# A change to a kernel

A Trainium2 kernel in Tile for eight cores. Each change is traced through the code before it is run; then its result is given, and at the end why.

## The inputs

From the reference program:

~~~python
D_MODEL = 1024
BATCH = 1
SEQ = 1024
DEPTH = 1
N_META = 16
HEAD_DIM = 64
ATTN_HEADS = (D_MODEL // 2) // HEAD_DIM
KV_HEADS = 2
GQA_GROUP = ATTN_HEADS // KV_HEADS
ATTN_WIDTH = ATTN_HEADS * HEAD_DIM
KV_WIDTH = KV_HEADS * HEAD_DIM
LRU_WIDTH = D_MODEL // 2
LRU_BLOCKS = 8
LRU_BLOCK = LRU_WIDTH // LRU_BLOCKS
LRU_C = 8.0
CONV_WIDTH = 4
WINDOW = 128
BLOCK = 128
PAD = BLOCK - N_META
MIX_WIDTH = ATTN_WIDTH + LRU_WIDTH
IN_WIDTH = ATTN_WIDTH + 2 * KV_WIDTH + 2 * LRU_WIDTH
D_FF = 4 * D_MODEL
EPS = 1e-6
NEG = -1e30
kernel_name = "hymba_griffin_swa_sink_hybrid"
_drawn_inputs = setup_float32
def setup_float32(seed: int = 0) -> dict:
    key = jax.random.key(0)
    ks = jax.random.split(key, 20)
    f32 = jnp.float32
    def nrm(k, shape, scale):
        return jax.random.normal(k, shape, f32) * scale
    u = jax.random.uniform(ks[10], (DEPTH, LRU_WIDTH), f32, 0.9, 0.999)
    a0 = u ** (1.0 / LRU_C)
    lru_lambda = jnp.log(a0) - jnp.log1p(-a0)
    return {
        "x": nrm(ks[0], (BATCH, SEQ, D_MODEL), 1.0),
        "meta_tokens": nrm(ks[1], (N_META, D_MODEL), 1.0),
        "g_pre_mix": 1.0 + nrm(ks[2], (DEPTH, D_MODEL), 0.05),
        "w_in": nrm(ks[3], (DEPTH, D_MODEL, IN_WIDTH), D_MODEL ** -0.5),
        "conv_w": nrm(ks[4], (DEPTH, CONV_WIDTH, LRU_WIDTH), CONV_WIDTH ** -0.5),
        "conv_b": nrm(ks[5], (DEPTH, LRU_WIDTH), 0.01),
        "w_a": nrm(ks[6], (DEPTH, LRU_BLOCKS, LRU_BLOCK, LRU_BLOCK), LRU_BLOCK ** -0.5),
        "b_a": nrm(ks[7], (DEPTH, LRU_WIDTH), 0.01),
        "w_x": nrm(ks[8], (DEPTH, LRU_BLOCKS, LRU_BLOCK, LRU_BLOCK), LRU_BLOCK ** -0.5),
        "b_x": nrm(ks[9], (DEPTH, LRU_WIDTH), 0.01),
        "lru_lambda": lru_lambda,
        "attn_sinks": nrm(ks[11], (DEPTH, ATTN_HEADS), 0.5),
        "w_out": nrm(ks[12], (DEPTH, MIX_WIDTH, D_MODEL), MIX_WIDTH ** -0.5),
        "g_post_mix": 1.0 + nrm(ks[13], (DEPTH, D_MODEL), 0.05),
        "g_pre_ffn": 1.0 + nrm(ks[14], (DEPTH, D_MODEL), 0.05),
        "w_ff1": nrm(ks[15], (DEPTH, D_MODEL, D_FF), D_MODEL ** -0.5),
        "w_ff2": nrm(ks[16], (DEPTH, D_FF, D_MODEL), D_FF ** -0.5),
        "g_post_ffn": 1.0 + nrm(ks[17], (DEPTH, D_MODEL), 0.05),
    }
def setup_float32(seed=0):
    import zlib
    import numpy as np
    out = dict(_drawn_inputs(seed))
    spreads = {}
    factors = {'b_a': 33.567, 'b_x': 25.66, 'attn_sinks': 8.0}
    for name, (base, spread) in spreads.items():
        noise = np.random.default_rng([zlib.crc32(name.encode()), seed]).standard_normal(out[name].shape)
        drawn = base * np.exp(spread * noise) if base else spread * noise
        out[name] = __import__('jax').numpy.asarray(drawn.astype(out[name].dtype))
    for name, factor in factors.items():
        out[name] = (out[name] * factor).astype(out[name].dtype)
    return out
def setup_inputs():
    return {k: jnp.asarray(v).astype(jnp.bfloat16) for k, v in setup_float32(0).items()}
~~~

## The kernel

This version passes the check below. Lines that stand in the diff are not repeated here, as marked.

~~~python
import concourse.bass as bass
import concourse.tile as tile
from concourse import mybir
from concourse.libnrt import (
    CoreAddress,
    get_dma_mask_from_physical,
    logical_to_physical_core_id,
)
from concourse.masks import make_identity
BF = mybir.dt.bfloat16
F32 = mybir.dt.float32
ACT = mybir.ActivationFunctionType
OP = mybir.AluOpType
AX = mybir.AxisListType
POOL = mybir.EngineType.Pool
SP = mybir.EngineType.SP
N_ARMS = 512
GROUP = [list(range(8))]
NEG = -1e30
EPS = 1e-6
def input_shard_spec():
    return {
        "conv_w": (None, None, "hbm"),
        "conv_b": (None, "hbm"),
        "w_a": (None, "hbm", None, None),
        "b_a": (None, "hbm"),
        "w_x": (None, "hbm", None, None),
        "b_x": (None, "hbm"),
        "lru_lambda": (None, "hbm"),
        "attn_sinks": (None, "hbm"),
        "w_ff1": (None, None, "hbm"),
        "w_ff2": (None, "hbm", None),
    }
def _route(arm, r):
    base = arm.logical - arm.logical % 8
    me = logical_to_physical_core_id(arm.logical, arm.node_id_4)
    to = logical_to_physical_core_id(base + r, arm.node_id_4)
    c = CoreAddress.from_physical(to)
    return dict(
        pid=c.pnc,
        routing_id=c.rid,
        dma_engine_mask=get_dma_mask_from_physical(me, to),
    )
def _n_engines(arm, src, dst):
    base = arm.logical - arm.logical % 8
    s = logical_to_physical_core_id(base + src, arm.node_id_4)
    d = logical_to_physical_core_id(base + dst, arm.node_id_4)
    return bin(get_dma_mask_from_physical(s, d)).count("1")
def kernel(tc, ins, outs):
    nc = tc.nc
    with (
        tc.sbuf_pool(name="const", bufs=1) as const,
        tc.sbuf_pool(name="work", bufs=2) as work,
        tc.psum_pool(name="psum", bufs=1) as psum,
    ):
        _body(tc, nc, ins, outs, const, work, psum)
def _body(tc, nc, ins, outs, const, work, psum):
    out = outs[0][0]
# ... lines 59 to 68 stand in the diff
    orx = [const.tile([128, 3, 1024], BF, name=f"orx{w}") for w in range(2)]
    xo = [const.tile([128, 1024], BF, name=f"xo{w}") for w in range(2)]
    xh = [const.tile([128, 1024], BF, name=f"xh{w}") for w in range(2)]
    w_xr = const.tile([128, 8, 256], BF, name="w_xr")
    w_yr = const.tile([128, 8, 256], BF, name="w_yr")
    w_q = const.tile([128, 8, 256], BF, name="w_q")
    w_k = const.tile([128, 8, 128], BF, name="w_k")
    w_v = const.tile([128, 8, 64], BF, name="w_v")
    wo = const.tile([128, 4, 1024], BF, name="wo")
    ff1 = [const.tile([128, 8, 512], BF, name=f"ff1_{i}") for i in range(4)]
    ff2 = [const.tile([128, 4, 1024], BF, name=f"ff2_{i}") for i in range(4)]
    mask = [const.tile([128, 256], BF, name=f"mask{w}") for w in range(2)]
    before = const.tile([128, 8], F32, name="before")
# ... lines 82 to 88 stand in the diff
    wab = const.tile([128, 2, 128], BF, name="wab")
    wxb = const.tile([128, 2, 128], BF, name="wxb")
    gom = const.tile([128, 1024], BF, name="gom")
    gof = const.tile([128, 1024], BF, name="gof")
    nc.vector.memset(wab[:], 0.0)
# ... lines 94 to 111 stand in the diff
    with tc.manual_schedule(engines={SP}):
        for arm in tc.SwitchCoreId([SP], n=N_ARMS):
            r = arm.logical % 8
            g, p = r // 2, r % 2
            for w in range(2):
                b = w * 4 + g
                nc.sync.dma_start(out=xo[w][:], in_=x_in[b * 128 : b * 128 + 128, :])
                if b == 0:
                    nc.sync.dma_start(out=xh[0][112:128, :], in_=ins["meta_tokens"][:, :])
                else:
                    nc.sync.dma_start(out=xh[w][:], in_=x_in[b * 128 - 128 : b * 128, :])
                if w == 0:
                    nc.sync.dma_start(out=w_xr[:], in_=w_in[:, :, 768 + p * 256 : 1024 + p * 256])
                    nc.sync.dma_start(out=w_k[:, :, 0:64], in_=w_in[:, :, 512 + p * 64 : 576 + p * 64])
                    nc.sync.dma_start(out=w_v[:], in_=w_in[:, :, 640 + p * 64 : 704 + p * 64])
                    nc.sync.dma_start(out=w_q[:], in_=w_in[:, :, p * 256 : 256 + p * 256])
                    nc.sync.dma_start(out=w_yr[:], in_=w_in[:, :, 1280 + p * 256 : 1536 + p * 256])
            for half in range(2):
                lo = half * 512 + p * 256
                nc.sync.dma_start(
                    out=wo[:, 2 * half : 2 * half + 2, :],
                    in_=w_out[lo : lo + 256, :].rearrange("(k p) d -> p k d", p=128),
                )
        nc.sync.dma_start(out=gom[:], in_=ins["g_post_mix"][0:1, :].to_broadcast([128, 1024]))
        for i in range(4):
            nc.sync.dma_start(out=ff1[i][:], in_=w1[:, :, i * 512 : i * 512 + 512])
# ... lines 138 to 185 stand in the diff
        )
        nmask = const.tile([128, 8], F32, name="nmask")
        nc.vector.tensor_scalar(
            out=nmask[:], in0=before[:], scalar1=-1.0, scalar2=1.0, op0=OP.mult, op1=OP.add
        )
        nmates = const.tile([128, 8], F32, name="nmates")
# ... lines 192 to 208 stand in the diff
        n = a.shape[1]
        e = work.tile([128, n], F32, name=f"e_{name}", tag=f"e{n}", bufs=4)
        if b is None:
            nc.vector.tensor_scalar(out=e[:], in0=a, scalar1=1024 * EPS, scalar2=None, op0=OP.add)
        else:
            nc.vector.tensor_scalar(
                out=e[:], in0=a, scalar1=b, scalar2=1024 * EPS, op0=OP.add, op1=OP.add
            )
# ... lines 217 to 229 stand in the diff
        sems=12,
    ) as cc:
        s_ag, s_mix, s_f, s_out = (
            cc.sems[0:2], (cc.sems[2:4], cc.sems[4:6]), (cc.sems[6:8], cc.sems[8:10]), cc.sems[10:12]
        )
        def swap(dst, src, sem):
            for arm in tc.SwitchCoreId([POOL], n=N_ARMS):
                cc.remote_dma(dst[:], src[:], remote_sem=sem, **_route(arm, arm.logical % 8 ^ 1))
            cc.wait_inc(sem, 16, acquire=[dst[:]], expected_ns=1200)
        carry = [None, None]
        hres = [None, None]
        h2t = [None, None]
        r2s = [None, None]
        def pair_norm(zs, scale, rx, sems, gain, res, dst, name):
            ss = work.tile([128, 2], F32, name=f"ssp_{name}", tag="ssp")
            vg = []
# ... lines 246 to 259 stand in the diff
                sumsq(nc.scalar, mix[:], ss[:, d : d + 1], f"p{d}{name}")
                mg = work.tile([128, 512], BF, name=f"mg{d}_{name}", tag=f"mg{d}", bufs=1)
                nc.vector.tensor_tensor(out=mg[:], in0=mix[:], in1=gain[:, cols], op=OP.mult)
                vg.append(mg)
            r = rstd32(ss[:, 0:1], ss[:, 1:2], name)
            r32 = work.tile([128, 1], F32, name=f"r32_{name}", tag="r32")
            nc.vector.tensor_scalar(out=r32[:], in0=r[:], scalar1=32.0, scalar2=None, op0=OP.mult)
            for d in range(2):
                cols = slice(d * 512, d * 512 + 512)
# ... lines 269 to 303 stand in the diff
                    nc.tensor.matmul(
                        zcv[:, t, :], diag[:, t, j, :], xr[:, t, j : j + 144], start=j == 0, stop=j == 3
                    )
            xc = work.tile([128, 2, 144], BF, name=f"xc_{n}", tag="xc")
            for t in range(2):
                nc.vector.tensor_scalar(
                    out=xc[:, t, :], in0=zcv[:, t, :], scalar1=cbf[:, t : t + 1], scalar2=None, op0=OP.add
# ... lines 311 to 317 stand in the diff
                    nc.tensor.matmul(
                        zgv[:, t, :], bias[0:1, t * 128 : t * 128 + 128], ones[:], start=False, stop=True
                    )
                tt = work.tile([128, 2, 144], F32, name=f"th{what}_{n}", tag=f"th{what}", bufs=1)
                nc.scalar.activation(tt[:], zgv, ACT.Tanh, scale=0.5)
                th.append(tt)
            thr, thi = th
            ylog = work.tile([128, 2, 144], F32, name=f"ylog_{n}", tag="ylog", bufs=1)
            for t in range(2):
                nc.vector.tensor_scalar(
# ... lines 328 to 343 stand in the diff
            )
            a1 = work.tile([128, 2, 144], F32, name=f"a1_{n}", tag="a1", bufs=1)
            nc.vector.scalar_tensor_tensor(
                out=a1[:], in0=a[:], scalar=1.0, in1=ic[:], op0=OP.add, op1=OP.mult
            )
            u = work.tile([128, 2, 144], F32, name=f"u_{n}", tag="u")
            nc.vector.scalar_tensor_tensor(
                out=u[:], in0=root[:], scalar=0.5, in1=a1[:], op0=OP.mult, op1=OP.mult
            )
            hl = work.tile([128, 2, 144], F32, name=f"hl_{n}", tag="hl", bufs=1)
            for t in range(2):
                nc.vector.tensor_tensor_scan(
                    hl[:, t, :], a[:, t, :], u[:, t, :], 0.0, op0=OP.mult, op1=OP.add
                )
            nc.vector.tensor_copy(ex[:, :, 1], hl[:, :, 127])
            inc = cc.remote_dma_broadcast_einops(
                ag[w][:], ex[:].rearrange("p t e -> p (t e)"), remote_sem=s_ag[w], repeat="R p f -> S p R f"
            )
            cc.wait_inc(s_ag[w], inc, acquire=[ag[w][:]])
            def fold(keep, skip, init, name):
                av = ag[w][:, :, 0:4:2]
                hv = ag[w][:, :, 1:4:2]
                kb = keep[:].unsqueeze(2).to_broadcast([128, 8, 2])
                sb = skip[:].unsqueeze(2).to_broadcast([128, 8, 2])
                am = work.tile([128, 8, 2], F32, name=f"am_{name}", tag="am")
                hm = work.tile([128, 8, 2], F32, name=f"hm_{name}", tag="hm")
                nc.vector.tensor_tensor(out=am[:], in0=av, in1=kb, op=OP.mult)
                nc.vector.tensor_tensor(out=hm[:], in0=hv, in1=kb, op=OP.mult)
                nc.vector.tensor_tensor(out=am[:], in0=am[:], in1=sb, op=OP.add)
                st = work.tile([128, 2, 8], F32, name=f"st_{name}", tag=f"st_{name}", bufs=1)
                for t in range(2):
                    nc.vector.tensor_tensor_scan(
                        st[:, t, :], am[:, :, t], hm[:, :, t],
# ... lines 377 to 391 stand in the diff
            yin = work.tile([128, 256], F32, name=f"yin_{n}", tag="yin", bufs=1)
            nc.vector.scalar_tensor_tensor(
                out=yin[:], in0=ysq[:], scalar=0.7978845608028654, in1=zyv, op0=OP.add, op1=OP.mult
            )
            nc.scalar.activation(yin[:], yin[:], ACT.Tanh)
            gy = work.tile([128, 2, 128], F32, name=f"gy_{n}", tag="gy")
            nc.vector.scalar_tensor_tensor(
                out=gy[:].rearrange("p t c -> p (t c)"), in0=yin[:], scalar=1.0, in1=zyv,
                op0=OP.add, op1=OP.mult,
            )
            cum = work.tile([128, 2, 144], F32, name=f"cum_{n}", tag="cum", bufs=1)
            for t in range(2):
                nc.vector.tensor_tensor_scan(
                    cum[:, t, :], a[:, t, :], zero[:], 1.0, op0=OP.mult, op1=OP.add
                )
            g1 = work.tile([128, 2, 128], F32, name=f"g1_{n}", tag="g1")
            nc.vector.scalar_tensor_tensor(
                out=g1[:], in0=hl[:, :, 16:144], scalar=0.5, in1=gy[:], op0=OP.mult, op1=OP.mult
            )
            g2 = work.tile([128, 2, 128], F32, name=f"g2_{n}", tag="g2")
# ... lines 412 to 444 stand in the diff
                    nc.tensor.matmul(o, qt[rows, j, :], kt[rows, :], start=True, stop=False)
                    nc.tensor.matmul(o, ident[:], mask[w][:], start=False, stop=True)
                nc.vector.tensor_reduce(
                    out=rm[:, 2 * i : 2 * i + 2], in_=s[:].rearrange("p (j c) -> p j c", j=2),
# ... lines 449 to 460 stand in the diff
            nc.scalar.activation(es[:], sm[:], ACT.Exp)
            den = work.tile([128, 4], F32, name=f"den_{n}", tag="den")
            pr = work.tile([128, 4, 256], BF, name=f"pr_{n}", tag="pr", bufs=1)
            for h in range(4):
                nc.scalar.activation(
                    pr[:, h, :], sc[h // 2][:, h % 2 * 256 : h % 2 * 256 + 256], ACT.Exp,
                    bias=nm[:, h : h + 1], scale=0.125, accum_out=den[:, h : h + 1],
                )
            nc.vector.tensor_tensor(out=den[:], in0=den[:], in1=es[:], op=OP.add)
            rd = work.tile([128, 4], F32, name=f"rd_{n}", tag="rd")
            nc.vector.reciprocal(out=rd[:], in_=den[:])
            for h in range(4):
# ... lines 473 to 519 stand in the diff
            r2 = const.tile([128, 1], F32, name=f"r2_{n}")
            nc.vector.tensor_scalar(
                out=r2[:], in0=rr[:], scalar1=rr[:], scalar2=1024.0, op0=OP.mult, op1=OP.mult
            )
            r2s[w] = r2
            if w == 0:
                carry[0] = fold(mates, nmates, None, "all")
        def ffn(w):
# ... lines 528 to 538 stand in the diff
                nc.scalar.activation(rl[:], z[:], ACT.Relu)
# ... lines 540 to 554 stand in the diff
                r_ = arm.logical % 8
                g, p = r_ // 2, r_ % 2
                if r_ == 0:
                    nc.sync.dma_start(out=out[w * 512 : w * 512 + 128, :], in_=fin[:])
                    total = sum(_n_engines(arm, s, 0) for s in range(2, 8))
                    cc.wait_inc(s_out[w], total, acquire=[orx[w][:]])
                    nc.sync.dma_start(
                        out=out[w * 512 + 128 : w * 512 + 512, :].rearrange("(g p) d -> p g d", p=128),
                        in_=orx[w][:],
                    )
                elif g:
                    rows = slice(p * 64, p * 64 + 64)
# ... lines 567 to 573 stand in the diff
~~~

## The check

Each version is built for the chip and then run in the instruction-level simulator with its race detector on. The run must end, and the outputs must be finite and agree with the reference within bounds. A version can fail by a data race, a semaphore race, a deadlock, NaN or inf, wrong values, a read of memory that it has not written, or a refusal by the build. The simulator fills memory that was never written with NaN and refuses most reads of bytes that still belong to an earlier tile. Tile gives a tile its slot at its first write; tiles of one tag take their slots in the order in which the code first writes them, while other ready work may be reordered; a deadlock over slots is found when the kernel is built.

## Change 1, to the kernel above

~~~diff
--- before.py
+++ after.py
@@ -59,10 +59,10 @@
     x_in = ins["x"][0]
     w_in = ins["w_in"][0].rearrange("(k p) c -> p k c", p=128)
     w_out = ins["w_out"][0]
-    def ps(name):
-        return psum.tile([128, 512], F32, name=name, tag="g", bufs=3)
-    def acc(name):
-        return psum.tile([128, 512], F32, name=name, tag="acc", bufs=3)
+    def ps(name, w, shape=(128, 512), dtype=F32):
+        return psum.tile(list(shape), dtype, name=name, tag=f"g{w}", bufs=3 - w)
+    def acc(name, n):
+        return psum.tile([128, n], F32, name=name, tag="acc", bufs=3)
     ag = [const.tile([128, 8, 4], F32, name=f"ag{w}") for w in range(2)]
     mrx = [[const.tile([128, 512], BF, name=f"mrx{w}{d}") for d in range(2)] for w in range(2)]
     frx = [[const.tile([128, 512], BF, name=f"frx{w}{d}") for d in range(2)] for w in range(2)]
@@ -82,7 +82,13 @@
     mates = const.tile([128, 8], F32, name="mates")
     ident = const.tile([128, 128], BF, name="ident")
     make_identity(nc, ident[:])
-    vec = const.tile([28, 128], BF, name="vec")
+    warm = const.tile([128, 2], F32, name="warm")
+    nc.vector.memset(warm[:], 0.0)
+    nc.scalar.activation(warm[:], warm[:], ACT.Softplus)
+    vec = const.tile([20, 128], BF, name="vec")
+    vec2 = const.tile([8, 128], BF, name="vec2")
+    wa = const.tile([128, 2, 64], BF, name="wa")
+    wx = const.tile([128, 2, 64], BF, name="wx")
     ba = const.tile([1, 256], BF, name="ba")
     bx = const.tile([1, 256], BF, name="bx")
     sink = const.tile([128, 4], BF, name="sink")
@@ -94,18 +100,16 @@
     nc.vector.memset(wxb[:], 0.0)
     ld = nc.scalar.dma_start
     ld(out=vec[0:8, :], in_=ins["g_pre_mix"][0].rearrange("(k p) -> k p", p=128))
-    ld(out=vec[16:18, :], in_=ins["lru_lambda"][0].rearrange("(t p) -> t p", p=128))
-    ld(out=vec[18:26, :], in_=ins["conv_w"][0].rearrange("w (t p) -> (w t) p", p=128))
-    ld(out=vec[26:28, :], in_=ins["conv_b"][0].rearrange("(t p) -> t p", p=128))
-    ld(out=vec[8:16, :], in_=ins["g_pre_ffn"][0].rearrange("(k p) -> k p", p=128))
+    ld(out=vec[8:10, :], in_=ins["lru_lambda"][0].rearrange("(t p) -> t p", p=128))
+    ld(out=vec[10:18, :], in_=ins["conv_w"][0].rearrange("w (t p) -> (w t) p", p=128))
+    ld(out=vec[18:20, :], in_=ins["conv_b"][0].rearrange("(t p) -> t p", p=128))
     ld2 = nc.gpsimd.dma_start
-    for dst, src in ((wab, "w_a"), (wxb, "w_x")):
-        blocks = ins[src][0].rearrange("(t i) c d -> i c t d", i=2)
-        for i in range(2):
-            ld2(out=dst[i * 64 : i * 64 + 64, :, i * 64 : i * 64 + 64], in_=blocks[i])
+    ld2(out=wa[:], in_=ins["w_a"][0].rearrange("(t i) c d -> (i c) t d", i=2))
+    ld2(out=wx[:], in_=ins["w_x"][0].rearrange("(t i) c d -> (i c) t d", i=2))
     ld2(out=ba[:], in_=ins["b_a"][:, :])
     ld2(out=bx[:], in_=ins["b_x"][:, :])
     ld2(out=sink[:], in_=ins["attn_sinks"][0:1, :].to_broadcast([128, 4]))
+    ld2(out=vec2[:], in_=ins["g_pre_ffn"][0].rearrange("(k p) -> k p", p=128))
     w1 = ins["w_ff1"][0].rearrange("(k p) f -> p k f", p=128)
     w2 = ins["w_ff2"][0].rearrange("(k p) d -> p k d", p=128)
     nc.vector.memset(xh[0][0:112, :], 0.0)
@@ -138,48 +142,59 @@
         for i in range(4):
             nc.sync.dma_start(out=ff2[i][:], in_=w2[:, i * 4 : i * 4 + 4, :])
         nc.sync.dma_start(out=gof[:], in_=ins["g_post_ffn"][0:1, :].to_broadcast([128, 1024]))
-    nc.gpsimd.memset(before[:], 0.0)
-    nc.gpsimd.memset(mates[:], 0.0)
-    nc.gpsimd.memset(mask[0][:], 0.0)
-    nc.gpsimd.affine_select(
-        out=mask[0][:, 0:128], in_=mask[0][:, 0:128], compare_op=OP.is_gt,
-        fill=NEG, base=0, pattern=[[1, 128]], channel_multiplier=-1,
-    )
-    nc.gpsimd.affine_select(
-        out=mask[0][:, 128:256], in_=mask[0][:, 128:256], compare_op=OP.is_ge,
-        fill=NEG, base=0, pattern=[[-1, 128]], channel_multiplier=1,
-    )
-    nc.gpsimd.tensor_copy(mask[1][:], mask[0][:])
-    for arm in tc.SwitchCoreId([POOL], n=N_ARMS):
-        r = arm.logical % 8
-        g, p = r // 2, r % 2
-        if g == 0:
-            nc.gpsimd.memset(mask[0][:, 0:112], NEG)
-        nc.gpsimd.memset(mates[:, p:8:2], 1.0)
-        if g:
-            nc.gpsimd.memset(before[:, p : 2 * g : 2], 1.0)
-    vt = psum.tile([128, 28], BF, name="vt", tag="g", bufs=3)
-    nc.tensor.transpose(vt[:], vec[:], ident[0:28, 0:28])
-    vf = const.tile([128, 28], F32, name="vf")
+    vt = ps("vt", 0, (128, 20), BF)
+    nc.tensor.transpose(vt[:], vec[:], ident[0:20, 0:20])
+    vf = const.tile([128, 20], F32, name="vf")
     nc.vector.tensor_copy(vf[:], vt[:])
-    gpmf, gpff, cbf = vf[:, 0:8], vf[:, 8:16], vf[:, 26:28]
+    gpmf, cbf = vf[:, 0:8], vf[:, 18:20]
+    gpff = const.tile([128, 8], F32, name="gpff")
     c4 = const.tile([128, 2], F32, name="c4")
-    nc.scalar.activation(c4[:], vf[:, 16:18], ACT.Softplus, scale=-1.0)
+    nc.scalar.activation(c4[:], vf[:, 8:10], ACT.Softplus, scale=-1.0)
+    nc.scalar.activation(warm[:], c4[:], ACT.Tanh)
     nc.vector.tensor_scalar(out=c4[:], in0=c4[:], scalar1=-4.0, scalar2=None, op0=OP.mult)
     diag = const.tile([128, 2, 4, 128], BF, name="diag")
-    for t in range(2):
-        for j in range(4):
-            c = 18 + 2 * j + t
-            nc.gpsimd.tensor_scalar(
-                out=diag[:, t, j, :], in0=ident[:], scalar1=vf[:, c : c + 1], scalar2=None, op0=OP.mult
-            )
+    def early_params():
+        for t in range(2):
+            for j in range(4):
+                c = 10 + 2 * j + t
+                nc.vector.tensor_scalar(
+                    out=diag[:, t, j, :], in0=ident[:], scalar1=vf[:, c : c + 1], scalar2=None, op0=OP.mult
+                )
+        for dst, src in ((wab, wa), (wxb, wx)):
+            for i in range(2):
+                rows = slice(i * 64, i * 64 + 64)
+                nc.vector.tensor_copy(dst[rows, :, rows], src[rows, :, :])
     ones = const.tile([1, 144], BF, name="ones")
     nc.vector.memset(ones[:], 1.0)
     mhalf = const.tile([128, 2], F32, name="mhalf")
     nc.vector.memset(mhalf[:], -0.5)
     zero = const.tile([128, 144], F32, name="zero")
     nc.vector.memset(zero[:], 0.0)
+    def build_masks():
+        nc.gpsimd.memset(before[:], 0.0)
+        nc.gpsimd.memset(mates[:], 0.0)
+        nc.gpsimd.memset(mask[0][:], 0.0)
+        nc.gpsimd.affine_select(
+            out=mask[0][:, 0:128], in_=mask[0][:, 0:128], compare_op=OP.is_gt,
+            fill=NEG, base=0, pattern=[[1, 128]], channel_multiplier=-1,
+        )
+        nc.gpsimd.affine_select(
+            out=mask[0][:, 128:256], in_=mask[0][:, 128:256], compare_op=OP.is_ge,
+            fill=NEG, base=0, pattern=[[-1, 128]], channel_multiplier=1,
+        )
+        nc.gpsimd.tensor_copy(mask[1][:], mask[0][:])
+        for arm in tc.SwitchCoreId([POOL], n=N_ARMS):
+            r = arm.logical % 8
+            g, p = r // 2, r % 2
+            if g == 0:
+                nc.gpsimd.memset(mask[0][:, 0:112], NEG)
+            nc.gpsimd.memset(mates[:, p:8:2], 1.0)
+            if g:
+                nc.gpsimd.memset(before[:, p : 2 * g : 2], 1.0)
     def late_params():
+        vt2 = ps("vt2", 0, (128, 8), BF)
+        nc.tensor.transpose(vt2[:], vec2[:], ident[0:8, 0:8])
+        nc.vector.tensor_copy(gpff[:], vt2[:])
         sinkf = const.tile([128, 4], F32, name="sinkf")
         nc.vector.tensor_copy(
             sinkf[:].rearrange("p (i j) -> p i j", i=2), sink[:].rearrange("p (j i) -> p i j", i=2)
@@ -192,17 +207,18 @@
         nc.vector.tensor_scalar(
             out=nmates[:], in0=mates[:], scalar1=-1.0, scalar2=1.0, op0=OP.mult, op1=OP.add
         )
-        nc.vector.tensor_copy(w_k[:, :, 64:128], w_k[:, :, 0:64])
-        return sinkf, nmask, nmates
+        nsink = const.tile([128, 4], F32, name="nsink")
+        nc.vector.tensor_scalar(out=nsink[:], in0=sinkf[:], scalar1=-1.0, scalar2=None, op0=OP.mult)
+        return sinkf, nsink, nmask, nmates
+    j1 = const.tile([128, 1024], BF, name="j1")
+    j2 = const.tile([128, 1024], BF, name="j2")
     def sumsq(eng, src, dst, name):
         n = src.shape[1]
         if eng is nc.scalar:
-            j1 = work.tile([128, n], BF, name=f"j1_{name}", tag="j1", bufs=1)
-            nc.scalar.activation(j1[:], src, ACT.Square, accum_out=dst)
+            nc.scalar.activation(j1[:, 0:n], src, ACT.Square, accum_out=dst)
         else:
-            j2 = work.tile([128, n], BF, name=f"j2_{name}", tag="j2", bufs=1)
             nc.vector.tensor_tensor_reduce(
-                out=j2[:], in0=src, in1=src, scale=1.0, scalar=0.0,
+                out=j2[:, 0:n], in0=src, in1=src, scale=1.0, scalar=0.0,
                 op0=OP.mult, op1=OP.add, accum_out=dst,
             )
     def rstd32(a, b, name):
@@ -217,13 +233,18 @@
         r = work.tile([128, n], F32, name=f"r_{name}", tag=f"r{n}", bufs=4)
         nc.gpsimd.tensor_tensor(out=r[:], in0=e[:], in1=mhalf[:, 0:n], op=OP.pow)
         return r
-    def evict_flip(dst, pt, gain):
+    def flip(dsts, src, gain, w, name):
+        pa = ps(f"pa_{name}", w, (128, 5, 128), BF)
+        pb = ps(f"pb_{name}", w, (128, 3, 128), BF)
+        for k in range(5):
+            nc.tensor.transpose(pa[:, k, :], src[:, k * 128 : k * 128 + 128], ident[:])
         nc.vector.tensor_tensor(
-            out=dst[:, 0:6, :], in0=pt[:, 0:6, :],
-            in1=gain[:, 0:6].unsqueeze(2).to_broadcast([128, 6, 128]), op=OP.mult,
+            out=dsts[0], in0=pa[:], in1=gain[:, 0:5].unsqueeze(2).to_broadcast([128, 5, 128]), op=OP.mult
         )
-        for k in range(6, 8):
-            nc.scalar.activation(dst[:, k, :], pt[:, k, :], ACT.Copy, scale=gain[:, k : k + 1])
+        for k in range(5, 8):
+            nc.tensor.transpose(pb[:, k - 5, :], src[:, k * 128 : k * 128 + 128], ident[:])
+        for k in range(5, 8):
+            nc.scalar.activation(dsts[1][:, k - 5, :], pb[:, k - 5, :], ACT.Copy, scale=gain[:, k : k + 1])
     with tc.collective(
         replica_groups=GROUP,
         shared_outs=[t[:] for t in (*ag, *mrx[0], *mrx[1], *frx[0], *frx[1], *orx)],
@@ -246,14 +267,14 @@
             for d in range(2):
                 cols = slice(d * 512, d * 512 + 512)
                 mp = work.tile([128, 512], BF, name=f"mp{d}_{name}", tag=f"mp{d}", bufs=1)
-                for lo, eng in ((0, nc.scalar), (256, nc.vector)):
-                    o, i = mp[:, lo : lo + 256], zs[d][:, lo : lo + 256]
-                    if eng is nc.scalar:
-                        nc.scalar.activation(o, i, ACT.Copy, scale=1.0 if scale is None else scale[:])
+                for i, z in enumerate(zs[d]):
+                    o = mp[:, i * 256 : i * 256 + z.shape[1]]
+                    if i == 0:
+                        nc.scalar.activation(o, z[:], ACT.Copy, scale=1.0 if scale is None else scale[:])
                     elif scale is None:
-                        nc.vector.tensor_copy(o, i)
+                        nc.vector.tensor_copy(o, z[:])
                     else:
-                        nc.vector.tensor_scalar(out=o, in0=i, scalar1=scale[:], scalar2=None, op0=OP.mult)
+                        nc.vector.tensor_scalar(out=o, in0=z[:], scalar1=scale[:], scalar2=None, op0=OP.mult)
                 swap(rx[d], mp, sems[d])
                 mix = work.tile([128, 512], BF, name=f"mix{d}_{name}", tag=f"mix{d}", bufs=1)
                 nc.vector.tensor_tensor(out=mix[:], in0=mp[:], in1=rx[d][:], op=OP.add)
@@ -269,35 +290,38 @@
                 nc.vector.scalar_tensor_tensor(
                     out=dst[:, cols], in0=vg[d][:], scalar=r32[:], in1=res[:, cols], op0=OP.mult, op1=OP.add
                 )
-        sinkf = nmask = nmates = None
+        sinkf = nsink = nmask = nmates = None
         def mixer(w):
-            nonlocal sinkf, nmask, nmates
+            nonlocal sinkf, nsink, nmask, nmates
             n = f"w{w}"
-            ut = work.tile([128, 8, 256], BF, name=f"ut_{n}", tag="ut")
+            uta = work.tile([128, 5, 256], BF, name=f"uta_{n}", tag="uta")
+            utb = work.tile([128, 3, 256], BF, name=f"utb_{n}", tag="utb")
+            def u_(k, lo, hi):
+                return uta[:, k, lo:hi] if k < 5 else utb[:, k - 5, lo:hi]
             ssx = work.tile([128, 2], F32, name=f"ssx_{n}", tag="ssx")
             sumsq(nc.scalar, xo[w][:], ssx[:, 0:1], "o" + n)
             sumsq(nc.vector, xh[w][:], ssx[:, 1:2], "h" + n)
             r = rstd32(ssx[:], None, "x" + n)
+            yield
             for i, src, col, what in ((0, xo[w], 128, "o"), (1, xh[w], 0, "h")):
                 xs = work.tile([128, 1024], BF, name=f"xs{what}_{n}", tag=f"xs{what}", bufs=1)
                 nc.vector.tensor_scalar(
                     out=xs[:], in0=src[:], scalar1=r[:, i : i + 1], scalar2=32.0, op0=OP.mult, op1=OP.mult
                 )
-                pt = psum.tile([128, 8, 128], BF, name=f"pt_{what}{n}", tag="g", bufs=3)
+                cols = slice(col, col + 128)
+                flip((uta[:, :, cols], utb[:, :, cols]), xs, gpmf, w, what + n)
+            yield
+            zx = ps(f"zx_{n}", w)
+            zxv = zx[:, 0:294].rearrange("p (t c) -> p t c", t=2)
+            for t in range(2):
                 for k in range(8):
-                    nc.tensor.transpose(pt[:, k, :], xs[:, k * 128 : k * 128 + 128], ident[:])
-                evict_flip(ut[:, :, col : col + 128], pt, gpmf)
-            zx = ps(f"zx_{n}")
-            zxv = zx[:, 0:294].rearrange("p (t c) -> p t c", t=2)
-            for t in range(2):
-                for k in range(8):
-                    nc.tensor.matmul(
-                        zxv[:, t, :], w_xr[:, k, t * 128 : t * 128 + 128], ut[:, k, 109:256],
+                    nc.tensor.matmul(
+                        zxv[:, t, :], w_xr[:, k, t * 128 : t * 128 + 128], u_(k, 109, 256),
                         start=k == 0, stop=k == 7,
                     )
             xr = work.tile([128, 2, 147], BF, name=f"xr_{n}", tag="xr")
             nc.scalar.copy(xr[:], zxv)
-            zc = ps(f"zc_{n}")
+            zc = ps(f"zc_{n}", w)
             zcv = zc[:, 0:288].rearrange("p (t c) -> p t c", t=2)
             for t in range(2):
                 for j in range(4):
@@ -311,7 +335,7 @@
                 )
             th = []
             for what, wb, bias in (("r", wab, ba), ("i", wxb, bx)):
-                zg = ps(f"zg{what}_{n}")
+                zg = ps(f"zg{what}_{n}", w)
                 zgv = zg[:, 0:288].rearrange("p (t c) -> p t c", t=2)
                 for t in range(2):
                     nc.tensor.matmul(zgv[:, t, :], wb[:, t, :], xc[:, t, :], start=True, stop=False)
@@ -328,16 +352,17 @@
                     out=ylog[:, t, :], in0=thr[:, t, :], scalar1=1.0, scalar2=c4[:, t : t + 1],
                     op0=OP.add, op1=OP.mult,
                 )
+            ysum = work.tile([128, 2], F32, name=f"ysum_{n}", tag="ysum")
+            nc.vector.tensor_reduce(out=ysum[:], in_=ylog[:, :, 0:128], axis=AX.X, op=OP.add)
             tn = work.tile([128, 2, 144], F32, name=f"tn_{n}", tag="tn", bufs=1)
             nc.scalar.activation(tn[:], ylog[:], ACT.Tanh, scale=0.5)
             a = work.tile([128, 2, 144], F32, name=f"a_{n}", tag="a")
             nc.scalar.activation(a[:], ylog[:], ACT.Exp)
             ex = work.tile([128, 2, 2], F32, name=f"ex_{n}", tag="ex")
-            ysum = work.tile([128, 2], F32, name=f"ysum_{n}", tag="ysum")
-            nc.vector.tensor_reduce(out=ysum[:], in_=ylog[:, :, 0:128], axis=AX.X, op=OP.add)
-            nc.scalar.activation(ex[:, :, 0], ysum[:], ACT.Exp)
+            e_ins = nc.scalar.activation(ex[:, :, 0], ysum[:], ACT.Exp)
             root = work.tile([128, 2, 144], F32, name=f"root_{n}", tag="root", bufs=1)
-            nc.scalar.activation(root[:], tn[:], ACT.Sqrt, scale=-1.0)
+            with tc.issue_after(e_ins.ins):
+                nc.scalar.activation(root[:], tn[:], ACT.Sqrt, scale=-1.0)
             ic = work.tile([128, 2, 144], F32, name=f"ic_{n}", tag="ic", bufs=1)
             nc.vector.scalar_tensor_tensor(
                 out=ic[:], in0=thi[:], scalar=1.0, in1=xc[:], op0=OP.add, op1=OP.mult
@@ -377,15 +402,14 @@
                         0.0 if init is None else init[:, t, 7:8], op0=OP.mult, op1=OP.add,
                     )
                 return st
-            if w == 0:
-                sinkf, nmask, nmates = late_params()
-            zy = ps(f"zy_{n}")
+            yield
+            zy = ps(f"zy_{n}", w)
             zyv = zy[:, 0:256]
             for t in range(2):
                 for k in range(8):
                     nc.tensor.matmul(
                         zyv[:, t * 128 : t * 128 + 128], w_yr[:, k, t * 128 : t * 128 + 128],
-                        ut[:, k, 128:256], start=k == 0, stop=k == 7,
+                        u_(k, 128, 256), start=k == 0, stop=k == 7,
                     )
             ysq = work.tile([128, 256], F32, name=f"ysq_{n}", tag="ysq", bufs=1)
             nc.scalar.activation(ysq[:], zyv, ACT.Square, scale=(0.044715 * 0.7978845608028654) ** 0.5)
@@ -412,33 +436,34 @@
             nc.vector.scalar_tensor_tensor(
                 out=g2[:], in0=cum[:, :, 16:144], scalar=0.5, in1=gy[:], op0=OP.mult, op1=OP.mult
             )
-            zk = ps(f"zk_{n}")
+            yield
+            zk = ps(f"zk_{n}", w)
             for k in range(8):
-                nc.tensor.matmul(zk[:, 0:256], w_k[:, k, :], ut[:, k, :], start=k == 0, stop=k == 7)
+                nc.tensor.matmul(zk[:, 0:256], w_k[:, k, :], u_(k, 0, 256), start=k == 0, stop=k == 7)
             kt = work.tile([128, 256], BF, name=f"kt_{n}", tag="kt")
             nc.scalar.copy(kt[:], zk[:, 0:256])
-            zv = ps(f"zv_{n}")
+            zv = ps(f"zv_{n}", w)
             for b in range(2):
                 for k in range(8):
                     nc.tensor.matmul(
-                        zv[:, b * 64 : b * 64 + 64], ut[:, k, b * 128 : b * 128 + 128], w_v[:, k, :],
+                        zv[:, b * 64 : b * 64 + 64], u_(k, b * 128, b * 128 + 128), w_v[:, k, :],
                         start=k == 0, stop=k == 7,
                     )
             v = work.tile([128, 2, 64], BF, name=f"v_{n}", tag="v")
             nc.scalar.copy(v[:], zv[:, 0:128].rearrange("p (b d) -> p b d", b=2))
-            zq = ps(f"zq_{n}")
+            zq = ps(f"zq_{n}", w)
             for t in range(2):
                 for k in range(8):
                     nc.tensor.matmul(
                         zq[:, t * 128 : t * 128 + 128], w_q[:, k, t * 128 : t * 128 + 128],
-                        ut[:, k, 128:256], start=k == 0, stop=k == 7,
+                        u_(k, 128, 256), start=k == 0, stop=k == 7,
                     )
             qt = work.tile([128, 2, 128], BF, name=f"qt_{n}", tag="qt")
             nc.scalar.copy(qt[:], zq[:, 0:256].rearrange("p (t c) -> p t c", t=2))
             rm = work.tile([128, 4], F32, name=f"rm_{n}", tag="rm")
             sc = []
             for i in range(2):
-                s = ps(f"s{i}_{n}")
+                s = ps(f"s{i}_{n}", w)
                 rows = slice(i * 64, i * 64 + 64)
                 for j in range(2):
                     o = s[:, j * 256 : j * 256 + 256]
@@ -449,12 +474,10 @@
                     axis=AX.X, op=OP.max,
                 )
                 sc.append(s)
-            m = work.tile([128, 4], F32, name=f"m_{n}", tag="m")
-            nc.vector.scalar_tensor_tensor(
-                out=m[:], in0=rm[:], scalar=0.125, in1=sinkf[:], op0=OP.mult, op1=OP.max
-            )
             nm = work.tile([128, 4], F32, name=f"nm_{n}", tag="nm")
-            nc.vector.tensor_scalar(out=nm[:], in0=m[:], scalar1=-1.0, scalar2=None, op0=OP.mult)
+            nc.vector.scalar_tensor_tensor(
+                out=nm[:], in0=rm[:], scalar=-0.125, in1=nsink[:], op0=OP.mult, op1=OP.min
+            )
             sm = work.tile([128, 4], F32, name=f"sm_{n}", tag="sm")
             nc.vector.tensor_tensor(out=sm[:], in0=sinkf[:], in1=nm[:], op=OP.add)
             es = work.tile([128, 4], F32, name=f"es_{n}", tag="es")
@@ -473,47 +496,49 @@
                 nc.vector.tensor_scalar(
                     out=pr[:, h, :], in0=pr[:, h, :], scalar1=rd[:, h : h + 1], scalar2=None, op0=OP.mult
                 )
-            pp = psum.tile([128, 8, 128], BF, name=f"pp_{n}", tag="g", bufs=3)
-            for h in range(4):
-                for b in range(2):
-                    nc.tensor.transpose(pp[:, 2 * h + b, :], pr[:, h, b * 128 : b * 128 + 128], ident[:])
-            pt = work.tile([128, 8, 128], BF, name=f"ptr_{n}", tag="ptr", bufs=1)
-            nc.vector.tensor_copy(pt[:, 0:4, :], pp[:, 0:4, :])
-            nc.scalar.copy(pt[:, 4:8, :], pp[:, 4:8, :])
-            zo = ps(f"zo_{n}")
+            pts = []
+            for i in range(2):
+                pp = ps(f"pp{i}_{n}", w, (128, 4, 128), BF)
+                for j in range(2):
+                    for b in range(2):
+                        nc.tensor.transpose(
+                            pp[:, 2 * j + b, :], pr[:, 2 * i + j, b * 128 : b * 128 + 128], ident[:]
+                        )
+                pt = work.tile([128, 4, 128], BF, name=f"ptr{i}_{n}", tag=f"ptr{i}", bufs=1)
+                if i:
+                    nc.scalar.copy(pt[:], pp[:])
+                else:
+                    nc.vector.tensor_copy(pt[:], pp[:])
+                pts.append(pt)
+            zo = ps(f"zo_{n}", w)
             zov = zo[:, 0:256].rearrange("p (j c) -> p j c", j=2)
             for h in range(4):
                 i, j = h // 2, h % 2
                 for b in range(2):
                     nc.tensor.matmul(
-                        zov[i * 64 : i * 64 + 64, j, :], v[:, b, :], pt[:, 2 * h + b, :],
+                        zov[i * 64 : i * 64 + 64, j, :], v[:, b, :], pts[i][:, 2 * j + b, :],
                         start=b == 0, stop=b == 1,
                     )
             cat = work.tile([128, 4, 128], BF, name=f"cat_{n}", tag="cat")
             nc.scalar.copy(cat[:, 0:2, :], zov)
+            yield
             h0 = fold(before, nmask, carry[0], f"in_{n}")
             for t in range(2):
                 nc.vector.scalar_tensor_tensor(
                     out=cat[:, 2 + t, :], in0=g2[:, t, :], scalar=h0[:, t, 7:8], in1=g1[:, t, :],
                     op0=OP.mult, op1=OP.add,
                 )
-            zs = []
-            for d in range(2):
-                z = acc(f"zm{d}_{n}")
+            zs = [[acc(f"zm0_{n}", 512)], [acc(f"zm1_{n}", 256), acc(f"zm2_{n}", 256)]]
+            for z, lo, hi in ((zs[0][0], 0, 512), (zs[1][0], 512, 768), (zs[1][1], 768, 1024)):
                 for c in range(4):
-                    nc.tensor.matmul(
-                        z[:], cat[:, c, :], wo[:, c, d * 512 : d * 512 + 512], start=c == 0, stop=c == 3
-                    )
-                zs.append(z)
+                    nc.tensor.matmul(z[:], cat[:, c, :], wo[:, c, lo:hi], start=c == 0, stop=c == 3)
             h = const.tile([128, 1024], BF, name=f"h_{n}")
             pair_norm(zs, None, mrx[w], s_mix[w], gom, xo[w], h, "m" + n)
             hres[w] = h
-            ht = const.tile([128, 8, 128], BF, name=f"ht_{n}")
-            pt = psum.tile([128, 8, 128], BF, name=f"pt_f{n}", tag="g", bufs=3)
-            for k in range(8):
-                nc.tensor.transpose(pt[:, k, :], h[:, k * 128 : k * 128 + 128], ident[:])
-            evict_flip(ht[:], pt, gpff)
-            h2t[w] = ht
+            hta = const.tile([128, 5, 128], BF, name=f"hta_{n}")
+            htb = const.tile([128, 3, 128], BF, name=f"htb_{n}")
+            flip((hta[:], htb[:]), h, gpff, w, "f" + n)
+            h2t[w] = lambda k: hta[:, k, :] if k < 5 else htb[:, k - 5, :]
             ssh = work.tile([128, 1], F32, name=f"ssh_{n}", tag="ssh")
             sumsq(nc.scalar, h[:], ssh[:], "f" + n)
             rr = rstd32(ssh[:], None, "f" + n)
@@ -528,11 +553,11 @@
             n = f"w{w}"
             act = const.tile([128, 16, 128], BF, name=f"act_{n}")
             for i in range(4):
-                z = psum.tile([128, 4, 128], F32, name=f"zf{i}_{n}", tag="ff1", bufs=2)
+                z = ps(f"zf{i}_{n}", 0, (128, 4, 128))
                 for j in range(4):
                     for k in range(8):
                         nc.tensor.matmul(
-                            z[:, j, :], ff1[i][:, k, j * 128 : j * 128 + 128], h2t[w][:, k, :],
+                            z[:, j, :], ff1[i][:, k, j * 128 : j * 128 + 128], h2t[w](k),
                             start=k == 0, stop=k == 7,
                         )
                 rl = work.tile([128, 4, 128], F32, name=f"rl{i}_{n}", tag="rl")
@@ -540,15 +565,13 @@
                 nc.vector.tensor_tensor(
                     out=act[:, i * 4 : i * 4 + 4, :], in0=rl[:], in1=rl[:], op=OP.mult
                 )
-            zs = []
-            for d in range(2):
-                z = acc(f"z2{d}_{n}")
+            yield
+            zs = [[acc(f"z20_{n}", 512)], [acc(f"z21_{n}", 256), acc(f"z22_{n}", 256)]]
+            for z, lo, hi in ((zs[0][0], 0, 512), (zs[1][0], 512, 768), (zs[1][1], 768, 1024)):
                 for c in range(16):
                     nc.tensor.matmul(
-                        z[:], act[:, c, :], ff2[c // 4][:, c % 4, d * 512 : d * 512 + 512],
-                        start=c == 0, stop=c == 15,
-                    )
-                zs.append(z)
+                        z[:], act[:, c, :], ff2[c // 4][:, c % 4, lo:hi], start=c == 0, stop=c == 15
+                    )
             fin = const.tile([128, 1024], BF, name=f"fin_{n}")
             pair_norm(zs, r2s[w], frx[w], s_f[w], gof, hres[w], fin, "e" + n)
             for arm in tc.SwitchCoreId([POOL, SP], n=N_ARMS):
@@ -567,7 +590,26 @@
                     cc.remote_dma(
                         orx[w][rows, g - 1, :], fin[rows, :], remote_sem=s_out[w], **_route(arm, 0)
                     )
-        mixer(0)
-        mixer(1)
-        ffn(0)
-        ffn(1)
+        ma, mb, fa, fb = mixer(0), mixer(1), ffn(0), ffn(1)
+        def go(stage):
+            next(stage, None)
+        go(ma)
+        early_params()
+        go(ma)
+        go(mb)
+        build_masks()
+        go(ma)
+        sinkf, nsink, nmask, nmates = late_params()
+        nc.vector.tensor_copy(w_k[:, :, 64:128], w_k[:, :, 0:64])
+        go(ma)
+        go(ma)
+        go(mb)
+        go(mb)
+        go(ma)
+        go(mb)
+        go(mb)
+        go(mb)
+        go(fa)
+        go(fa)
+        go(fb)
+        go(fb)
~~~

### Trace

1. Hunks in order.
- PSUM tags become `g0` (3), `g1` (2), `acc` (3); `ff1` (2) goes.
- New `warm`, `vec2`, `wa`, `wx`; `vec` shrinks to 20 rows.
- Loads are re-indexed; `w_a` and `w_x` are staged.
- Masks move into `build_masks`, `diag` into `early_params`.
- `late_params` gains `vt2`, `gpff`, `nsink`; the `w_k` copy moves out.
- `j1`, `j2` become const; `flip` replaces `evict_flip`.
- `pair_norm` takes lists of banks.
- `mixer` and `ffn` become generators; `ut`, `ht` and `pp` split.
- `root` gets an order edge; the tail interleaves stages.

2. PSUM. Before: 3 + 3 + 2 = 8 banks. After: 3 + 2 + 3 = 8. The largest tiles are `(128, 4, 128)` F32 and `[128, 512]` F32, 2048 bytes. `pa` takes 5·128·2 = 1280 bytes. Every tile fits one bank and all eight are used.

3. Parameter indices. `vec` rows 0:8, 8:10, 10:18 and 18:20 are all loaded, so the transpose with `ident[0:20, 0:20]` reads nothing unwritten. `conv_w` as `(w t)` puts tap j, half t at 10+2j+t: first 10, middle j=2,t=0 at 14, last 17. `c = 10 + 2 * j + t` agrees. Lambda is `vf[:, 8:10]`; the bias is `vf[:, 18:20]`.

4. Gate blocks. `"(t i) c d -> (i c) t d"`: i steps 64·64 = 4096 elements and c steps 64, so (i c) merges uniformly. `wa[i*64+c, t, d]` is copied to `dst[rows, :, rows]`, shapes [64,2,64]. The other quadrants keep `nc.vector.memset(wab[:], 0.0)`, earlier in the code and overlapping the copy's tile. The values equal the old loads.

5. Are the generators advanced far enough? `mixer` has five yields, so it needs six calls. `ma` gets calls 1 (norm), 2 (flip), 3 (gate and broadcast), 4 (zy), 5 (attention), 6 (output). `mb` gets one, then two, then three: six. `ffn` has one yield and two calls each. No body is cut short.

6. Are names bound before use? `diag`, `wab`, `wxb` are filled by `early_params` after `ma` call 1; their first reader is call 3. `build_masks` writes `before` and `mates` before `late_params` reads them. `gpff`, `nsink`, `nmask` and the duplicated half of `w_k` are written before calls 5 and 6. The outer assignment `sinkf, nsink, nmask, nmates = late_params()` rebinds the cells `mixer` names nonlocal. `u_` and the `h2t` lambda close over each generator's own frame. None of these names is read as None.

7. Does `g1` with two slots lock up? `mb` call 2: `pa_o` slot 0, `pb_o` slot 1, `pa_h` slot 0 after the VectorE read, `pb_h` slot 1 after the ScalarE reads. Attention: `zq` is copied out before the scores need its slot; `s0` and `s1` hold both slots, each until its two Exp reads; then `pp0`, `pp1`, then `zo` in `pp0`'s slot after `pts[0]` is copied. No reader of a held tile needs a later tile of the tag, except that the Exp reads of `s0` need `s1` through `nm`, and `s1` has the other slot. For `g0` three slots rotate through vt, four flip tiles, zx, zc, zgr, zgi, vt2, zy; `vt2` is released by the copy to `gpff`. It closes.

8. `acc`: `zm0`, `zm1`, `zm2` fill three slots. Trip d=0 reads one 512-wide tile into `mp[:, 0:512]` on ScalarE; d=1 puts 256 on ScalarE and 256 on VectorE. The second mixer waits for those copies, which come earlier in code and need none of its tiles. The column ranges 0:512, 512:768, 768:1024 cover 1024.

9. Accumulation bits. The Trainium skill's PSUM page says that a starting matmul clears the bits over the bank and written quadrants. In `zm1` and `zm2` each group has its own bank. In `zx` half t=0 stops before t=1 starts; in `zov` each head's pair finishes before the next. No open sum loses its bits.

10. Work tags with one slot under the interleave. `hl_w0` is last read by `g1` in `ma` call 4, before `mb` call 3 writes `hl_w1`. `cum`, `yin`, `pr`, `ptr` of w0 end in calls 4 and 5, before `mb` reuses them. `a`, `g1`, `g2`, `cat`, `uta`, `utb` have two slots and two users. No slot cycle.

11. Collective order. Pool now does broadcast 0, broadcast 1, swaps of w0, swaps of w1. Each wait has its own semaphore group, such as `s_ag[w]`, and every core follows the same order, so a peer's increment never sits behind a wait for this core's later stage. `build_masks` precedes the first such wait. `ag[0]` and `ag[1]` are separate tiles.

12. Operands. `flip` on VectorE reads one PSUM tensor and an SBUF broadcast; ScalarE takes a [128,1] scale. All GpSimd operands are SBUF. `nm` = min(-0.125·rm, -sink) equals the old negated maximum. `issue_after` puts `root` behind the `ex` Exp on the same engine; that Exp needs only `ysum`, so no cycle. `warm` is zeroed first and its result is unused; its Tanh read of `c4` precedes the in-place multiply as a tracked hazard.

13. Space in bytes per partition, rounding to 32. Large const tiles: 145408 (orx 12288, x tiles 8192, projection weights 15360, wo 8192, ff weights 65536, masks 1024, gains 4096, mrx/frx 8192, diag 2048, act 8192, h, ht, fin 12288). Small const: 4960. `j1`, `j2`: 4096. Large work tiles: 56768 (ut 8192, xs 4096, xr 1216, xc 1152, scan tiles 13824, y and gate tiles 9344, kt/v/qt 2560, pr/ptr/cat 6144, mp/mix/mg 6144, rl 4096). Small work: 1728. Total 212960. The SBUF page gives 224 − 16 KiB, about 208 KiB = 212992.

14. By the same count the old version took 212192; the change adds 768 (`wa`, `wx`, `vec2` and small ones, less `m` and part of `vf`). The printed tiles fit with 32 bytes left. Whether the builder reserves anything further is not shown, so this remains a possible refusal, not an established one.

15. Weighing: indices, names, slots, banks and semaphores all close. The riskiest new access is the `gpff` read in the second-stage flip, closed by `nc.vector.tensor_copy(gpff[:], vt2[:])` in `late_params`, before call 6. The remaining doubt is the space margin. The forecast is a pass.

Verdict before the run: it passes the check (chance of passing: 66 in 100).

### Result

The version was refused by the build.

~~~text
ValueError: Not enough space for pool "work" with 57.125 kb per partition, max_allocated=0 in MemoryType.SB. There was 57 kb per partition left
Pool allocated at kernel.py:62
~~~

## Trying a fix

The message sets the need of pool "work", 57.125 kb or 58496 bytes, against the 57 kb left in SBUF: about 128 bytes short. Step 13 counts the same 58496 for the pool, but 154464 bytes of const tiles, which would leave 58528. The builder leaves about 160 bytes fewer, likely through left-out lines or a reservation, so step 14's margin of 32 is false. `wa` and `wx`, 256 bytes each, and `vec2`, also 256, are the main additions. A repair must free over 128 bytes. The tag `gy` holds two slots of 1024 bytes, yet `gy_w0` is last read by `g1` and `g2` in `ma` call 4, before `mb` call 4 writes `gy_w1`. One slot suffices there, and no line of the change is undone.

~~~diff
--- before.py
+++ after.py
@@ -419,5 +419,5 @@
             )
             nc.scalar.activation(yin[:], yin[:], ACT.Tanh)
-            gy = work.tile([128, 2, 128], F32, name=f"gy_{n}", tag="gy")
+            gy = work.tile([128, 2, 128], F32, name=f"gy_{n}", tag="gy", bufs=1)
             nc.vector.scalar_tensor_tensor(
                 out=gy[:].rearrange("p t c -> p (t c)"), in0=yin[:], scalar=1.0, in1=zyv,
~~~

The pool falls by 1024 bytes to 57472, or 56.125 kb, below the 57 kb left by 896 bytes. `gy_w1` waits only for the `g1` and `g2` operations of w0, which stand earlier in the code and need nothing from w1, so the single slot closes no cycle. The first build stopped at allocation, so a slot, order or race fault behind it remains possible; the printed stages show none. Chance of passing: 83 in 100.

The patched version passed the check.

The run confirms that 1024 bytes off the pool are enough and that one `gy` slot builds without a deadlock; it was not run on a chip. The missing 160 bytes cannot lie in left-out kernel lines: the diff fills every gap marked in the kernel. They may be a reservation or a tile made inside a helper, and nothing printed shows which. By the message's figures the shortage is exactly 128 bytes, so a repair need not free more than that. "waits only for" holds of the slot: the write also reads `yin` and `zy` of w1. The patch cures the fault and gives up overlap across the two `gy` tiles. One `kt` slot would free 512 bytes.

## Why change 1 failed

The rule comes from the message: a pool must fit in what the pools before it leave. The change adds 768 bytes net; moving `j1` and `j2` into const is neutral. If the 160 bytes that nothing printed accounts for were taken there too, the passing kernel had 640 bytes spare. That margin alone protected it.

On a chip. The build refuses this version, so no program exists and nothing reaches a chip.

The trace in hindsight. Steps 13 and 14 reached the right place and stopped short. Step 13's sums are correct for the printed tiles. It then took "about 208 KiB = 212992" as an exact limit, although the SBUF page writes ≈208 KiB usable.

Step 14 named a possible refusal, and step 15 still forecast a pass. Before the run, the printed code showed a growth that left a margin of only 32 bytes, so any reserve above that refuses the build. That should have outweighed a forecast of a pass. The 160 bytes themselves could not be read from the printed lines.

Step 11 reasons as if `cc.wait_inc` could hold Pool ("sits behind a wait"). By default it executes nothing and holds no engine; this core's later accesses to the `acquire` buffers wait. The patched version passed, so the conclusion about order stands for the check without that premise.

To carry over. When a change adds SBUF tiles to a nearly full kernel, add up the pools in bytes with 32-byte rounding, and treat a remainder of a few dozen bytes against the SBUF page's ≈208 KiB as a likely refusal.
